# A change to a kernel

A Trainium2 kernel in Tile for eight cores. Each change is traced through the code before it is run; then its result is given, and at the end why.

## The inputs

From the reference program:

~~~python
D_MODEL = 2048
BATCH = 1
SEQ = 512
DEPTH = 1
DEC_BATCH = 1
DEC_SEQ = 1024
PAST_LEN = 128
HEAD_DIM = 64
N_HEADS_A = 16
N_KV_HEADS_A = 4
GROUP_A = N_HEADS_A // N_KV_HEADS_A
WINDOW = 128
BLOCK = 128
N_HEADS_B = 8
D_A = N_HEADS_A * HEAD_DIM
D_KV_A = N_KV_HEADS_A * HEAD_DIM
D_B = N_HEADS_B * 2 * HEAD_DIM
D_MIX = D_A + D_B
SPLIT_WIDTHS = [D_A, D_KV_A, D_KV_A, D_A, D_B, D_B, D_B, D_B]
D_IN_PROJ = sum(SPLIT_WIDTHS)
SPLIT_POINTS = [int(c) for c in np.cumsum(SPLIT_WIDTHS)[:-1]]
NUM_BUCKETS = 32
MAX_DISTANCE = 128
EPS = 1e-6
kernel_name = "hymba_swa_sink_diffattn_t5bias_encoder"
_drawn_inputs = setup_float32
def setup_float32(seed: int = 0) -> dict:
    key = jax.random.key(0)
    ks = jax.random.split(key, 13)
    f32 = jnp.float32
    return {
        "x_prompt": jax.random.normal(ks[0], (BATCH, SEQ, D_MODEL), f32),
        "x_sample": jax.random.normal(ks[1], (DEC_BATCH, DEC_SEQ, D_MODEL), f32),
        "norm_g": 1.0 + 0.05 * jax.random.normal(ks[2], (DEPTH, D_MODEL), f32),
        "w_in": jax.random.normal(ks[3], (DEPTH, D_MODEL, D_IN_PROJ), f32) * D_MODEL ** -0.5,
        "w_out": jax.random.normal(ks[4], (DEPTH, D_MIX, D_MODEL), f32) * D_MIX ** -0.5,
        "sink": 0.5 * jax.random.normal(ks[5], (DEPTH, N_HEADS_A), f32),
        "lambda_q1": 0.1 * jax.random.normal(ks[6], (DEPTH, HEAD_DIM), f32),
        "lambda_k1": 0.1 * jax.random.normal(ks[7], (DEPTH, HEAD_DIM), f32),
        "lambda_q2": 0.1 * jax.random.normal(ks[8], (DEPTH, HEAD_DIM), f32),
        "lambda_k2": 0.1 * jax.random.normal(ks[9], (DEPTH, HEAD_DIM), f32),
        "subln_g": 1.0 + 0.05 * jax.random.normal(ks[10], (DEPTH, 2 * HEAD_DIM), f32),
        "rel_bias": 0.1 * jax.random.normal(ks[11], (NUM_BUCKETS, N_HEADS_A + N_HEADS_B), f32),
        "final_g": 1.0 + 0.05 * jax.random.normal(ks[12], (D_MODEL,), f32),
    }
def setup_float32(seed=0):
    import zlib
    import numpy as np
    out = dict(_drawn_inputs(seed))
    spreads = {}
    factors = {'sink': 8.0, 'lambda_q1': 6.483, 'lambda_k2': 8.0, 'subln_g': 3.083}
    for name, (base, spread) in spreads.items():
        noise = np.random.default_rng([zlib.crc32(name.encode()), seed]).standard_normal(out[name].shape)
        drawn = base * np.exp(spread * noise) if base else spread * noise
        out[name] = __import__('jax').numpy.asarray(drawn.astype(out[name].dtype))
    for name, factor in factors.items():
        out[name] = (out[name] * factor).astype(out[name].dtype)
    return out
def setup_inputs():
    return {k: jnp.asarray(v).astype(jnp.bfloat16) for k, v in setup_float32(0).items()}
~~~

## The kernel

This version passes the check below.

~~~python
import numpy as np
import ml_dtypes
from concourse import bass, mybir
from concourse.libnrt import PhysicalAddress, get_dma_mask_from_physical, logical_to_physical_core_id
BF = mybir.dt.bfloat16
F32 = mybir.dt.float32
ACTF = mybir.ActivationFunctionType
OP = mybir.AluOpType
AX = mybir.AxisListType
GROUPS = [list(range(8))]
D = 2048
EPS = 1e-6
KB_ = 1024
def input_shard_spec():
    return {}
def _bucket(rel):
    n = abs(rel)
    if n < 8:
        b = n
    else:
        b = 15
        for lo, hi, v in ((8, 12, 8), (12, 16, 9), (16, 23, 10), (23, 32, 11), (32, 46, 12), (46, 64, 13), (64, 91, 14)):
            if lo <= n < hi:
                b = v
    return b + (16 if rel > 0 else 0)
def _consts():
    oh = np.zeros((32, 512), np.float32)
    mask = np.ones((3, 512), np.float32)
    for i in range(511):
        rel = 255 - i
        oh[_bucket(rel), i] = 1.0
        if abs(rel) > 128:
            mask[0:2, i] = 0.0
    ident = np.eye(128, dtype=np.float32)
    anti = ident[::-1].copy()
    pair = (np.arange(128)[:, None] % 32 == np.arange(128)[None, :] % 32).astype(np.float32) / D
    bf = ml_dtypes.bfloat16
    return oh.astype(bf), mask, ident.astype(bf), anti.astype(bf), pair
def kernel(tc, ins, outs):
    nc = tc.nc
    oh_np, mask_np, ident_np, anti_np, pair_np = _consts()
    c_oh = nc.inline_tensor(oh_np, name="c_oh")
    c_mask = nc.inline_tensor(mask_np, name="c_mask")
    c_id = nc.inline_tensor(ident_np, name="c_id")
    c_anti = nc.inline_tensor(anti_np, name="c_anti")
    c_pair = nc.inline_tensor(pair_np, name="c_pair")
    w_in = ins["w_in"][0]
    w_out = ins["w_out"][0]
    xs = ins["x_sample"][0]
    xp = ins["x_prompt"][0]
    u_dram = nc.dram_tensor("u_scratch", [3, 512], BF)
    pidS = nc.sync.partition_id()
    pidP = nc.gpsimd.partition_id()
    with (
        tc.sbuf_pool(name="map", bufs=1) as mp,
        tc.sbuf_pool(name="keep", bufs=1) as kp,
        tc.sbuf_pool(name="work", bufs=2) as wk,
        tc.psum_pool(name="psum", bufs=1) as ps,
    ):
        def mtile(shape, dt, name, off):
            return mp.tile(shape, dt, name=name, offset=off)
        xT = [mtile([128, 8, 8, 128], BF, f"xT{b}", b * 16 * KB_) for b in range(3)]
        Wt = mtile([128, 16, 384], BF, "Wt", 48 * KB_)
        Wg = mtile([128, 16, 512], BF, "Wg", 60 * KB_)
        xown = [mtile([128, 2, 1024], BF, f"xown{b}", (112 + 4 * b) * KB_) for b in range(3)]
        mine = [mtile([128, 8, 128], BF, f"mine{b}", (106 + 2 * b) * KB_) for b in range(3)]
        WO_OFF = [0, 4, 8, 12, 116, 120, 124, 16, 20, 24, 28, 48, 52, 56, 32, 36]
        man = tc.manual_schedule(engines={mybir.EngineType.PE, mybir.EngineType.Pool, mybir.EngineType.DVE, mybir.EngineType.Activation, mybir.EngineType.SP})
        man.__enter__()
        xsrc = [xs[0:512], xs[512:1024], xp]
        par = pidS % 2
        def load_x(b):
            rows = bass.ds((pidS // 2) * 128, 128)
            nc.sync.dma_start(out=xown[b][:, 0, :], in_=xsrc[b][rows, bass.ds(par * 1024, 1024)])
            nc.sync.dma_start(out=xown[b][:, 1, :], in_=xsrc[b][rows, bass.ds((1 - par) * 1024, 1024)])
        load_x(0)
        ident = kp.tile([128, 128], BF, name="ident")
        nc.scalar.dma_start(out=ident[:], in_=c_id[:, :])
        grow = kp.tile([8, 128], BF, name="grow")
        nc.sync.dma_start(out=grow[:], in_=ins["norm_g"][0].rearrange("(k p) -> k p", p=128)[bass.ds(par * 8, 8), :])
        w_k = w_in.rearrange("(k p) c -> p k c", p=128)
        def load_w(kg):
            sl = slice(kg * 4, kg * 4 + 4)
            o = []
            own = lambda c0: bass.ds(pidS * 128 + c0, 128)
            prs = lambda c0: bass.ds((pidS // 2) * 64 + c0, 64)
            for dst, src in ((Wt[:, sl, 0:128], own(2560)), (Wt[:, sl, 128:256], own(3584)), (Wt[:, sl, 256:384], own(0)),
                             (Wg[:, sl, 0:64], prs(1024)), (Wg[:, sl, 64:128], prs(1280)), (Wg[:, sl, 128:256], own(1536)),
                             (Wg[:, sl, 256:384], own(4608)), (Wg[:, sl, 384:512], own(5632))):
                o.append(nc.sync.dma_start(out=dst, in_=w_k[:, sl, src]))
            return o
        load_w(0)
        oh = kp.tile([32, 512], BF, name="oh")
        nc.sync.dma_start(out=oh[:], in_=c_oh[:, :])
        mask = kp.tile([3, 512], F32, name="mask")
        nc.sync.dma_start(out=mask[:], in_=c_mask[:, :])
        anti = kp.tile([128, 128], BF, name="anti")
        nc.sync.dma_start(out=anti[:], in_=c_anti[:, :])
        rb = kp.tile([32, 3], BF, name="rb")
        nc.sync.dma_start(out=rb[:, 0:2], in_=ins["rel_bias"][:, bass.ds(pidS * 2, 2)])
        nc.sync.dma_start(out=rb[:, 2:3], in_=ins["rel_bias"][:, bass.ds(pidS + 16, 1)])
        w_after = load_w(2)
        load_w(1)
        load_x(1)
        load_w(3)
        load_x(2)
        bcon = kp.tile([128, 4], BF, name="bcon")
        nc.sync.dma_start(out=bcon[:, 0:1], in_=ins["rel_bias"][15:16, bass.ds(pidS + 16, 1)].partition_broadcast(128))
        nc.sync.dma_start(out=bcon[:, 1:2], in_=ins["rel_bias"][31:32, bass.ds(pidS + 16, 1)].partition_broadcast(128))
        nc.sync.dma_start(out=bcon[:, 2:4], in_=ins["sink"][0:1, bass.ds(pidS * 2, 2)].partition_broadcast(128))
        lam4 = kp.tile([128, 4, 64], BF, name="lam4")
        for i, n in enumerate(("lambda_q1", "lambda_k1", "lambda_q2", "lambda_k2")):
            nc.sync.dma_start(out=lam4[:, i, :], in_=ins[n][0:1, :].partition_broadcast(128))
        subr = kp.tile([128, 128], BF, name="subr")
        nc.sync.dma_start(out=subr[:], in_=ins["subln_g"][0:1, :].partition_broadcast(128))
        pair = kp.tile([128, 128], F32, name="pair")
        nc.sync.dma_start(out=pair[:], in_=c_pair[:, :])
        neghalf = kp.tile([128, 1], F32, name="neghalf")
        nc.vector.memset(neghalf[:], -0.5)
        obs = [kp.tile([128, 129], F32, name=f"ob{i}") for i in range(3)]
        for i in range(3):
            nc.vector.memset(obs[i][:, 128:129], (128 * EPS) ** 0.5)
        gT = kp.tile([128, 8], F32, name="gT")
        pg = ps.tile([128, 8], BF, name="pg", tag="tp")
        nc.tensor.transpose(pg[:], grow[:], ident[0:8, 0:8])
        nc.vector.tensor_copy(gT[:], pg[:])
        mas = [kp.tile([128, 8, 2, 32], BF, name=f"ma{u}") for u in range(6)]
        cm1 = tc.collective(replica_groups=GROUPS, shared_outs=[t[:] for t in xT] + [t[:] for t in mas[:3]], sems=10)
        cc1 = cm1.__enter__()
        def hold(inst, until, why):
            tc.add_manual_dep(inst, until.name, mybir.DependencyInfo(mybir.DependencyClass.Sync, mybir.DependencyReason.DATA), reason=why)
        def prep(b):
            x2 = xown[b]
            junk = mtile([128, 1024], BF, f"junkA{b}", 124 * KB_)
            junk2 = mtile([128, 1024], BF, f"junkB{b}", 126 * KB_)
            ss = wk.tile([128, 2], F32, name=f"ss{b}", tag="ssx")
            nc.scalar.activation(junk[:], x2[:, 1, :], ACTF.Square, scale=D ** -0.5, accum_out=ss[:, 0:1])
            nc.vector.tensor_tensor_reduce(out=junk2[:], in0=x2[:, 0, :], in1=x2[:, 0, :], scale=1.0 / D, scalar=0.0,
                                           op0=OP.mult, op1=OP.add, accum_out=ss[:, 1:2])
            ms = wk.tile([128, 1], F32, name=f"ms{b}", tag="msx")
            nc.vector.tensor_scalar(ms[:], ss[:, 0:1], ss[:, 1:2], EPS, OP.add, OP.add)
            rr = wk.tile([128, 1], F32, name=f"rr{b}", tag="rrx")
            nc.gpsimd.tensor_tensor(rr[:], ms[:], neghalf[:], OP.pow)
            nc.vector.tensor_scalar(x2[:, 0, :], x2[:, 0, :], rr[:], None, OP.mult)
            for q in range(2):
                pt = ps.tile([128, 4, 128], BF, name=f"pt{b}{q}", tag="st" if b == 0 else "tp", bufs=2 if b == 0 else 1)
                for k in range(4):
                    kk = 4 * q + k
                    nc.tensor.transpose(pt[:, k, :], x2[:, 0, kk * 128:kk * 128 + 128], ident[:])
                st_ = 2 if b == 0 and q == 0 else 4
                for k0 in range(0, 4, st_):
                    kk = 4 * q + k0
                    ev = nc.vector.tensor_tensor(mine[b][:, kk:kk + st_, :], pt[:, k0:k0 + st_, :],
                                                 gT[:, kk:kk + st_].unsqueeze(2).broadcast_to([128, st_, 128]), OP.mult)
                if b == 0 and q == 1:
                    hold(w_after[0].ins, ev.ins, "weights behind the first gather")
            if b > 0:
                gather(b, ((0, 4, 2 * b + 1), (4, 8, 2 * b + 2)))
        def gather(b, pieces, after=None):
            incs = []
            for lo, hi, q in pieces:
                incs.append(cc1.remote_dma_broadcast_einops(xT[b][:, :, lo:hi, :], mine[b][:, lo:hi, :], remote_sem=cc1.sems[q],
                                                            repeat="R p k f -> S p R k f"))
                if after is not None:
                    hold(cc1.triggers[-1].ins, after.ins, "second half behind the weights")
            for (lo, hi, q), inc in zip(pieces, incs):
                cc1.wait_inc(cc1.sems[q], inc, acquire=[xT[b][:, :, lo:hi, :]])
        prep(0)
        gather(0, ((0, 2, 0), (2, 4, 1)))
        E = kp.tile([128, 3, 384], BF, name="E")
        Hk = kp.tile([128, 3, 384], BF, name="Hk")
        def u_table():
            pu = ps.tile([3, 512], F32, name="pu", tag="tp")
            nc.tensor.matmul(pu[:], lhsT=rb[:], rhs=oh[:], start=True, stop=True)
            uf = kp.tile([3, 512], F32, name="uf")
            nc.scalar.activation(uf[:], pu[:], ACTF.Exp)
            ub = kp.tile([3, 512], BF, name="ub")
            nc.vector.tensor_tensor(ub[:], uf[:], mask[:], OP.mult)
            nc.gpsimd.dma_start(out=u_dram[:, :], in_=ub[:])
        def hk_load():
            for h in range(3):
                base = u_dram[h:h + 1, 0:384]
                src = bass.AP(tensor=base.tensor, offset=base.offset, ap=[[1, 128], [1, 384]])
                nc.gpsimd.dma_start(out=Hk[:, h, :], in_=src)
        def e_tables():
            for h in range(3):
                pe = ps.tile([128, 384], F32, name=f"pe{h}", tag="tp")
                nc.tensor.matmul(pe[:], lhsT=anti[:], rhs=Hk[:, h, :], start=True, stop=True)
                nc.vector.tensor_copy(E[:, h, :], pe[:])
        SEQ = [(0, 1024), (1024, 512)]
        qA = kp.tile([128, 1536], BF, name="qA")
        qB = kp.tile([128, 1536], BF, name="qB")
        kB = kp.tile([128, 1536], BF, name="kB")
        kA = kp.tile([128, 1536], BF, name="kA")
        vv = kp.tile([128, 12, 194], BF, name="vv")
        g2 = kp.tile([128, 12, 256], BF, name="g2")
        nc.gpsimd.memset(vv[:, :, 64:65], 1.0)
        nc.gpsimd.memset(vv[:, :, 193:194], 1.0)
        SLOT = {"qB": 0, "kB": 128, "qA": 256}
        QK = {"qA": qA, "qB": qB, "kB": kB}
        KORD = [0, 1, 2, 3, 8, 9, 10, 11, 4, 5, 6, 7, 12, 13, 14, 15]
        def mm_T(acc, b, nm, k):
            nc.tensor.matmul(acc, lhsT=Wt[:, k, SLOT[nm]:SLOT[nm] + 128], rhs=xT[b][:, k // 8:8:2, k % 8, :], start=(k == KORD[0]), stop=(k == KORD[-1]))
        def mm_tok(acc, b, i, k):
            nc.tensor.matmul(acc, lhsT=xT[b][:, 2 * i + k // 8, k % 8, :], rhs=Wg[:, k, :], start=(k == KORD[0]), stop=(k == KORD[-1]))
        def ev_T(acc, b, nm):
            nc.scalar.copy(QK[nm][:, b * 512:b * 512 + 512], acc)
        def ev_tok(acc, b, i):
            t = b * 4 + i
            th = wk.tile([128, 2, 128], F32, name=f"th{t}", tag="th")
            gsrc = acc[:, 0:512].rearrange("p (s c) -> p s c", s=2)[:, :, 128:256]
            nc.scalar.activation(th[:], gsrc, ACTF.Tanh, scale=0.5)
            nc.vector.scalar_tensor_tensor(g2[:, t, :].rearrange("p (s c) -> p s c", s=2), th[:], 1.0, gsrc, OP.add, OP.mult)
            nc.gpsimd.tensor_tensor(g2[:, t, 128:256], g2[:, t, 128:256], sub4[:], OP.mult)
            kd = wk.tile([128, 2, 64], BF, name=f"kd{t}", tag="kd", bufs=4)
            nc.vector.tensor_copy(kd[:], acc[:, 0:64].unsqueeze(1).broadcast_to([128, 2, 64]))
            nc.vector.tensor_copy(vv[:, t, 0:64], acc[:, 64:128])
            nc.vector.tensor_copy(vv[:, t, 65:193], acc[:, 256:384])
            KD[t] = kd
        KD = {}
        def tr_k(t):
            kd = KD[t]
            pk = ps.tile([128, 128], BF, name=f"pk{t}", tag="tp")
            nc.tensor.transpose(pk[:], kd[:].rearrange("p a d -> p (a d)"), ident[:])
            nc.vector.tensor_copy(kA[:, t * 128:t * 128 + 128], pk[:])
        PB = {}
        PBOFF = [76, 80, 84, 88, 92, 96, 100, 112]
        def b_scores(s, kb, q0):
            t0, n = SEQ[s]
            nb = n // 128
            if q0 == 0:
                if s == 1:
                    PB[s, kb] = mtile([128, 2, 512], BF, f"PBp{kb}", (104 + 2 * kb) * KB_)
                else:
                    PB[s, kb] = mtile([128, 2, 1024], BF, f"PBs{kb}", PBOFF[kb] * KB_)
            pb = PB[s, kb]
            if True:
                st = ps.tile([128, 2, 512], F32, name=f"stB{s}{kb}{q0}", tag="st", bufs=2)
                for c in range(2):
                    nc.tensor.matmul(st[:, c, :], lhsT=kB[64 * c:64 * c + 64, t0 + kb * 128:t0 + kb * 128 + 128],
                                     rhs=qB[64 * c:64 * c + 64, t0 + q0:t0 + q0 + 512], start=True, stop=True)
                a, z = q0 // 128, q0 // 128 + 4
                segs = [(a, min(z, kb - 1), bconf[:, 1:2]), (max(a, kb - 1), min(z, kb + 2), None), (max(a, kb + 2), z, bconf[:, 0:1])]
                for lo, hi, bias in segs:
                    if lo >= hi:
                        continue
                    o = pb[:, :, lo * 128:hi * 128]
                    i_ = st[:, :, lo * 128 - q0:hi * 128 - q0]
                    if bias is None:
                        nc.scalar.activation(o, i_, ACTF.Exp, scale=0.125)
                        j0 = (lo - kb + 1) * 128
                        w = (hi - lo) * 128
                        nc.vector.tensor_tensor(o, o, E[:, 2:3, j0:j0 + w].broadcast_to([128, 2, w]), OP.mult)
                    else:
                        nc.scalar.activation(o, i_, ACTF.Exp, scale=0.125, bias=bias)
        PA = {}
        def a_scores(s, kb):
            t0, n = SEQ[s]
            nb = n // 128
            lo, hi = max(0, kb - 1), min(nb, kb + 2)
            w = (hi - lo) * 128
            j0 = (lo - kb + 1) * 128
            st = ps.tile([128, 2, 512], F32, name=f"stA{s}{kb}", tag="st", bufs=2)
            for h in range(2):
                nc.tensor.matmul(st[:, h, 0:w], lhsT=kA[64 * h:64 * h + 64, t0 + kb * 128:t0 + kb * 128 + 128],
                                 rhs=qA[64 * h:64 * h + 64, t0 + lo * 128:t0 + hi * 128], start=True, stop=True)
            pa = wk.tile([128, 2, 384], BF, name=f"PA{s}{kb}", tag="PA", bufs=8)
            PA[s, kb] = (pa, lo)
            nc.scalar.activation(pa[:, :, 0:w], st[:, :, 0:w], ACTF.Exp, scale=0.125)
            nc.vector.tensor_tensor(pa[:, :, 0:w], pa[:, :, 0:w], E[:, 0:2, j0:j0 + w], OP.mult)
        def new_mT(u):
            return wk.tile([128, 8, 2, 32], BF, name=f"mT{u}", tag="mT", bufs=3)
        MX = {}
        def pv_block(s, qb, tag="pv"):
            t0, n = SEQ[s]
            nb = n // 128
            t = t0 // 128 + qb
            nbuf = 1 if tag == "pv" else 2
            if tag == "st":
                pv = ps.tile([128, 2, 512], F32, name=f"pv{t}", tag=tag, bufs=2)[:, 0, :]
            else:
                pv = ps.tile([128, 512], F32, name=f"pv{t}", tag=tag, bufs=nbuf)
            kbs = list(range(max(0, qb - 1), min(nb, qb + 2)))
            for h in range(2):
                for kb in kbs:
                    pa, lo = PA[s, kb]
                    j = (qb - lo) * 128
                    nc.tensor.matmul(pv[:, 129 * h:129 * h + 65], lhsT=pa[:, h, j:j + 128], rhs=vv[:, t0 // 128 + kb, 0:65],
                                     start=(kb == kbs[0]), stop=(kb == kbs[-1]))
            for c in range(2):
                for kb in range(nb):
                    nc.tensor.matmul(pv[:, 194 + 129 * c:323 + 129 * c], lhsT=PB[s, kb][:, c, qb * 128:qb * 128 + 128],
                                     rhs=vv[:, t0 // 128 + kb, 65:194], start=(kb == 0), stop=(kb == nb - 1))
            rc = wk.tile([128, 4], F32, name=f"rc{t}", tag="rc", bufs=4)
            nc.vector.tensor_tensor(rc[:], pv[:, 64:452:129], es4[:], OP.add)
            nc.vector.reciprocal(rc[:], rc[:])
            nc.vector.tensor_tensor(rc[:], rc[:], mul4[:], OP.mult)
            t1 = wk.tile([128, 128], F32, name=f"t1{t}", tag="t1")
            nc.scalar.activation(t1[:], pv[:, 194:322], ACTF.Copy, scale=rc[:, 2:3])
            ob = obs[t % 3]
            nc.vector.scalar_tensor_tensor(ob[:, 0:128], pv[:, 323:451], rc[:, 3:4], t1[:], OP.mult, OP.add)
            mx = wk.tile([128, 256], BF, name=f"mx{t}", tag="mx")
            for h in range(2):
                nc.vector.scalar_tensor_tensor(mx[:, 64 * h:64 * h + 64], pv[:, 129 * h:129 * h + 64], rc[:, h:h + 1],
                                               g2[:, t, 64 * h:64 * h + 64], OP.mult, OP.mult)
            oj = wk.tile([128, 129], BF, name=f"oj{t}", tag="oj")
            sB = wk.tile([128, 1], F32, name=f"sB{t}", tag="sB", bufs=4)
            nc.scalar.activation(oj[:], ob[:], ACTF.Square, scale=128 ** -0.5, accum_out=sB[:])
            rB = wk.tile([128, 1], F32, name=f"rB{t}", tag="rB", bufs=4)
            nc.gpsimd.tensor_tensor(rB[:], sB[:], neghalf[:], OP.pow)
            MX[t] = (mx, ob, rB)
        def tr_m(t, mT):
            mx, ob, rB = MX[t]
            nc.vector.scalar_tensor_tensor(mx[:, 128:256], ob[:, 0:128], rB[:], g2[:, t, 128:256], OP.mult, OP.mult)
            pm = ps.tile([128, 2, 128], BF, name=f"pm{t}", tag="tp")
            for a in range(2):
                nc.tensor.transpose(pm[:, a, :], mx[:, 128 * a:128 * a + 128], ident[:])
            qi = t % 2
            nc.vector.tensor_copy(mT[:, 4 * qi:4 * qi + 4, :, :].rearrange("p s a t -> p a s t"),
                                  pm[:].rearrange("p a (s t) -> p a s t", s=4))
        def a2a(u, mT):
            cc, sem = (cc1, 7 + u) if u < 3 else (CC2[0], 3 + u)
            inc = cc.remote_dma_broadcast_einops(mas[u][:], mT[:], remote_sem=cc.sems[sem], rearrange="R p S a t -> S p R a t")
            cc.wait_inc(cc.sems[sem], inc, acquire=[mas[u][:]])
        CC2 = []
        accs = []
        accs.append(ps.tile([128, 512], F32, name="ip0", tag="mm", bufs=2))
        accs.append(ps.tile([128, 512], F32, name="ip1", tag="mm", bufs=2))
        s0 = ps.tile([128, 2, 512], F32, name="ip2", tag="st", bufs=2)
        s1 = ps.tile([128, 2, 512], F32, name="ip3", tag="st", bufs=2)
        a6 = ps.tile([128, 512], F32, name="ip6", tag="pv")
        views = [accs[0][:], accs[1][:], s0[:, 0, :], s0[:, 1, :], s1[:, 0, :], s1[:, 1, :], a6[:]]
        for j, k in enumerate(KORD):
            for i, nm in enumerate(("qB", "kB", "qA")):
                mm_T(views[i], 0, nm, k)
            for i in range(4):
                mm_tok(views[3 + i], 0, i, k)
            if j == 0:
                u_table()
                gather(0, ((4, 8, 2),), w_after[4])
                hk_load()
            if j == 10:
                prep(1)
        prep(2)
        fgb = kp.tile([128, 512], BF, name="fgb")
        xres = kp.tile([128, 6, 512], BF, name="xres")
        def out_consts():
            for j in range(4):
                hs = slice(32 * j, 32 * j + 32)
                cs = slice(512 * j, 512 * j + 512)
                nc.sync.dma_start(out=fgb[hs, :], in_=ins["final_g"][cs].unsqueeze(0).partition_broadcast(32))
                nc.sync.dma_start(out=xres[hs, 0:4, :], in_=xs.rearrange("(u t) c -> t u c", u=4)[bass.ds(pidS * 32, 32), :, cs])
                nc.sync.dma_start(out=xres[hs, 4:6, :], in_=xp.rearrange("(u t) c -> t u c", u=2)[bass.ds(pidS * 32, 32), :, cs])
        out_consts()
        bconf = kp.tile([128, 2], F32, name="bconf")
        nc.vector.tensor_copy(bconf[:], bcon[:, 0:2])
        es4 = kp.tile([128, 4], F32, name="es4")
        nc.vector.memset(es4[:], 0.0)
        nc.scalar.activation(es4[:, 0:2], bcon[:, 2:4], ACTF.Exp)
        lj = kp.tile([128, 64], F32, name="lj")
        ls = kp.tile([128, 2], F32, name="ls")
        for i in range(2):
            nc.vector.tensor_tensor_reduce(out=lj[:], in0=lam4[:, 2 * i, :], in1=lam4[:, 2 * i + 1, :], scale=1.0, scalar=0.0,
                                           op0=OP.mult, op1=OP.add, accum_out=ls[:, i:i + 1])
        nc.scalar.activation(ls[:], ls[:], ACTF.Exp)
        mul4 = kp.tile([128, 4], F32, name="mul4")
        nc.vector.memset(mul4[:, 0:2], 0.5)
        nc.vector.memset(mul4[:, 2:3], 1.0)
        nc.vector.tensor_tensor(mul4[:, 3:4], ls[:, 1:2], ls[:, 0:1], OP.subtract)
        nc.vector.tensor_scalar(mul4[:, 3:4], mul4[:, 3:4], -0.2, None, OP.add)
        sub4 = kp.tile([128, 128], BF, name="sub4")
        nc.vector.tensor_scalar(sub4[:], subr[:], 0.4, None, OP.mult)
        man.__exit__(None, None, None)
        for i, nm in enumerate(("qB", "kB", "qA")):
            ev_T(views[i], 0, nm)
        for i in range(4):
            ev_tok(views[3 + i], 0, i)
        w_ok = w_out.rearrange("(k p) c -> p k c", p=128)
        WO = {}
        def load_wo(lo, hi):
            t = mtile([128, hi - lo, 2048], BF, f"wo{lo}", WO_OFF[lo] * KB_)
            nc.sync.dma_start(out=t[:], in_=w_ok[:, lo:hi, :])
            for kc in range(lo, hi):
                WO[kc] = t[:, kc - lo, :]
        def groups(b):
            out = []
            def half(box, mk, one, fin, hf):
                def go():
                    if hf == 0:
                        box.append(mk())
                    for k in KORD[8 * hf:8 * hf + 8]:
                        one(box[0][:], k)
                    if hf == 1:
                        fin(box[0][:])
                return go
            for nm in ("kB", "qB", "qA"):
                box = []
                mk = lambda nm=nm: ps.tile([128, 512], F32, name=f"ac{nm}{b}", tag="mm", bufs=2)
                for hf in range(2):
                    out.append(half(box, mk, lambda a, k, nm=nm: mm_T(a, b, nm, k), lambda a, nm=nm: ev_T(a, b, nm), hf))
            for i in range(4):
                box = []
                mk = lambda i=i: ps.tile([128, 512], F32, name=f"at{b}{i}", tag="mm", bufs=2)
                for hf in range(2):
                    out.append(half(box, mk, lambda a, k, i=i: mm_tok(a, b, i, k), lambda a, i=i: ev_tok(a, b, i), hf))
            return out
        def run(groups_, fills):
            for i, g in enumerate(groups_):
                g()
                for f in fills.get(i, ()):
                    f()
        B = lambda s, kb, q0=0: (lambda: b_scores(s, kb, q0))
        A = lambda s, kb: (lambda: a_scores(s, kb))
        TK = lambda t: (lambda: tr_k(t))
        run(groups(1), {
            0: [TK(0)],
            1: [e_tables, TK(1), B(0, 0)],
            2: [TK(2), B(0, 1)],
            3: [TK(3), B(0, 2)],
            4: [B(0, 3)],
            5: [A(0, 0), B(0, 0, 512)],
            6: [A(0, 1), B(0, 1, 512)],
            7: [B(0, 2, 512), A(0, 2)],
            8: [TK(4), B(0, 3, 512)],
            9: [B(0, 4), A(0, 3)],
            10: [TK(5), B(0, 4, 512), B(0, 5)],
            11: [B(0, 5, 512), A(0, 4)],
            12: [TK(6), B(0, 6), B(0, 6, 512)],
            13: [A(0, 5), B(0, 7), B(0, 7, 512)],
        })
        load_wo(0, 2)
        load_wo(2, 4)
        load_wo(4, 7)
        load_wo(7, 9)
        load_wo(9, 11)
        mTs = [new_mT(u) for u in range(6)]
        PV = lambda s, qb, tag="pv": (lambda: pv_block(s, qb, tag))
        TM = lambda t, mT: (lambda: tr_m(t, mT))
        def SEND(b, mT):
            return lambda: a2a(b, mT)
        run(groups(2), {
            0: [TK(7), A(0, 6), PV(0, 0)],
            1: [A(0, 7)],
            2: [TM(0, mTs[0]), PV(0, 1)],
            3: [PV(0, 2)],
            4: [TM(1, mTs[0]), SEND(0, mTs[0])],
            5: [TM(2, mTs[1]), PV(0, 3), lambda: load_wo(11, 14)],
            6: [B(1, 0), PV(0, 4)],
            7: [TM(3, mTs[1]), SEND(1, mTs[1]), B(1, 1)],
            8: [TM(4, mTs[2]), PV(0, 5), TK(8)],
            9: [A(1, 0), B(1, 2)],
            10: [TM(5, mTs[2]), SEND(2, mTs[2]), PV(0, 6), TK(9)],
            11: [B(1, 3), A(1, 1)],
            12: [TM(6, mTs[3]), PV(0, 7), TK(10)],
            13: [A(1, 2)],
        })
        load_wo(14, 15)
        load_wo(15, 16)
        YOFF = [40, 60, 68, 76, 84, 92]
        YA = [mtile([128, 8, 512], BF, f"yall{u}", YOFF[u] * KB_) for u in range(6)]
        PY = {}
        def op_part(u, lo, hi):
            if lo == 0:
                PY[u] = ps.tile([128, 512], F32, name=f"py{u}", tag="mm", bufs=2)
            py, ma = PY[u], mas[u]
            for kc in range(lo, hi):
                a, r = kc // 8, kc % 8
                for j in range(4):
                    nc.tensor.matmul(py[32 * j:32 * j + 32, :], lhsT=ma[:, r, a, :], rhs=WO[kc][:, j * 512:j * 512 + 512],
                                     start=(kc == 0), stop=(kc == 15), tile_position=(0, 32 * j))
        FIN = {}
        def op_fin(u):
            py = PY[u]
            z = wk.tile([128, 512], F32, name=f"z{u}", tag="z")
            zj = wk.tile([128, 512], BF, name=f"zj{u}", tag="zj")
            zs = wk.tile([128, 1], F32, name=f"zs{u}", tag="zs")
            nc.vector.tensor_tensor(z[:], py[:], xres[:, u, :], OP.add)
            nc.scalar.activation(zj[:], z[:], ACTF.Square, accum_out=zs[:])
            FIN[u] = (z, zs)
        ZR = {}
        def op_out(u):
            z, zs = FIN[u]
            pz = ps.tile([128, 1], F32, name=f"pz{u}", tag="tp")
            nc.tensor.matmul(pz[:], lhsT=pair[:], rhs=zs[:], start=True, stop=True)
            zr = wk.tile([128, 1], F32, name=f"zr{u}", tag="zr")
            zm = wk.tile([128, 1], F32, name=f"zm{u}", tag="zm")
            nc.vector.tensor_scalar(zm[:], pz[:], EPS, None, OP.add)
            nc.gpsimd.tensor_tensor(zr[:], zm[:], neghalf[:], OP.pow)
            ZR[u] = zr
        def op_send(u):
            z, zr = FIN[u][0], ZR[u]
            y = wk.tile([128, 512], BF, name=f"y{u}", tag="y")
            nc.vector.scalar_tensor_tensor(y[:], z[:], zr[:], fgb[:], OP.mult, OP.mult)
            yall = YA[u]
            cc = CC2[0]
            o = outs[1][0][u * 256:u * 256 + 256] if u < 4 else outs[0][0][(u - 4) * 256:(u - 4) * 256 + 256]
            if True:
                for arm in tc.SwitchCoreId([mybir.EngineType.Pool, mybir.EngineType.SP], n=256):
                    rank = arm.logical % 8
                    node = arm.node_id_4 & 1
                    first = arm.logical % 128 - rank
                    phys = [logical_to_physical_core_id(first + r, node, trn_type="TRN2") for r in range(8)]
                    to = PhysicalAddress.from_phys(phys[0])
                    cc.remote_dma(yall[:, rank, :], y[:], remote_sem=cc.sems[u], pid=to.pnc, routing_id=to.rid,
                                  dma_engine_mask=get_dma_mask_from_physical(phys[rank], phys[0]))
                    if rank == 0:
                        total = sum(bin(get_dma_mask_from_physical(p, phys[0])).count("1") for p in phys)
                        cc.wait_inc(cc.sems[u], total, acquire=[yall[:]])
                        for j in range(4):
                            nc.sync.dma_start(out=o.rearrange("(r t) c -> t r c", t=32)[:, :, j * 512:j * 512 + 512], in_=yall[32 * j:32 * j + 32, :, :])
        cm1.__exit__(None, None, None)
        cm2 = tc.collective(replica_groups=GROUPS, shared_outs=[t[:] for t in YA] + [t[:] for t in mas[3:]], sems=9)
        CC2.append(cm2.__enter__())
        man = tc.manual_schedule(engines={mybir.EngineType.PE, mybir.EngineType.Pool, mybir.EngineType.DVE, mybir.EngineType.Activation, mybir.EngineType.SP})
        man.__enter__()
        OP_ = lambda u, lo: (lambda: op_part(u, lo, lo + 2))
        FI = lambda u: (lambda: op_fin(u))
        OU = lambda u: (lambda: op_out(u))
        OS = lambda u: (lambda: op_send(u))
        run([OP_(u, lo) for u in range(6) for lo in range(0, 16, 2)], {
            0: [TM(7, mTs[3]), SEND(3, mTs[3])],
            2: [TK(11)],
            3: [PV(1, 0)],
            4: [A(1, 3)],
            6: [PV(1, 1, "st")],
            8: [FI(0)],
            10: [TM(8, mTs[4]), PV(1, 2)],
            12: [OU(0)],
            13: [TM(9, mTs[4]), SEND(4, mTs[4]), PV(1, 3, "st")],
            15: [OS(0)],
            16: [FI(1)],
            17: [TM(10, mTs[5])],
            19: [OU(1)],
            20: [TM(11, mTs[5]), SEND(5, mTs[5])],
            22: [OS(1)],
            24: [FI(2)],
            27: [OU(2)],
            30: [OS(2)],
            32: [FI(3)],
            35: [OU(3)],
            38: [OS(3)],
            40: [FI(4)],
            43: [OU(4)],
            46: [OS(4)],
            47: [FI(5), OU(5), OS(5)],
        })
        man.__exit__(None, None, None)
        cm2.__exit__(None, None, None)
~~~

## The check

Each version is built for the chip and then run in the instruction-level simulator with its race detector on. The run must end, and the outputs must be finite and agree with the reference within bounds. A version can fail by a data race, a semaphore race, a deadlock, NaN or inf, wrong values, a read of memory that it has not written, or a refusal by the build. The simulator fills memory that was never written with NaN and refuses most reads of bytes that still belong to an earlier tile. Tile gives a tile its slot at its first write; tiles of one tag take their slots in the order in which the code first writes them, while other ready work may be reordered; a deadlock over slots is found when the kernel is built. The race detector takes semaphore waits and drains, with what follows from them, as order. Queue order serves between TensorE's matmuls and transposes, except in the row-tile case below; on another engine it does not order a compute instruction's write after an earlier compute instruction's read, whatever the distance. It also counts as data races, when nothing orders them, two engines on one PSUM bank and 32-partition quadrant, reads included; two matmuls from different row tiles of one tiling mode into one bank and quadrant; and two Pool instructions in which different Q7 cores both read or both write the same 16 partitions, the cores being counted from each operand's start partition. A wait on an engine's compute instruction covers its earlier compute instructions. Most reads of SBUF or PSUM bytes last written under another tensor's name are refused, padding included.

## Change 1, to the kernel above

~~~diff
--- before.py
+++ after.py
@@ -11,6 +11,8 @@
 D = 2048
 EPS = 1e-6
 KB_ = 1024
+L_MIN, L_MAX = 1e-20, 1e20
+B_MIN, B_MAX = 2e-9, 5e8
 def input_shard_spec():
     return {}
 def _bucket(rel):
@@ -35,10 +37,15 @@
     anti = ident[::-1].copy()
     pair = (np.arange(128)[:, None] % 32 == np.arange(128)[None, :] % 32).astype(np.float32) / D
     bf = ml_dtypes.bfloat16
-    return oh.astype(bf), mask, ident.astype(bf), anti.astype(bf), pair
+    ohr = np.zeros_like(oh)
+    ohr[:, :511] = oh[:, 510::-1]
+    amask = np.zeros((3, 512), np.float32)
+    amask[mask == 0] = -1e30
+    amask[:, :511] = amask[:, 510::-1]
+    return oh.astype(bf), mask, ident.astype(bf), anti.astype(bf), pair, ohr.astype(bf), amask
 def kernel(tc, ins, outs):
     nc = tc.nc
-    oh_np, mask_np, ident_np, anti_np, pair_np = _consts()
+    oh_np, mask_np, ident_np, anti_np, pair_np, ohr_np, amask_np = _consts()
     c_oh = nc.inline_tensor(oh_np, name="c_oh")
     c_mask = nc.inline_tensor(mask_np, name="c_mask")
     c_id = nc.inline_tensor(ident_np, name="c_id")
@@ -48,7 +55,10 @@
     w_out = ins["w_out"][0]
     xs = ins["x_sample"][0]
     xp = ins["x_prompt"][0]
+    c_ohr = nc.inline_tensor(ohr_np, name="c_ohr")
+    c_amask = nc.inline_tensor(amask_np, name="c_amask")
     u_dram = nc.dram_tensor("u_scratch", [3, 512], BF)
+    u2_dram = nc.dram_tensor("u2_scratch", [3, 512], BF)
     pidS = nc.sync.partition_id()
     pidP = nc.gpsimd.partition_id()
     with (
@@ -90,9 +100,9 @@
                 o.append(nc.sync.dma_start(out=dst, in_=w_k[:, sl, src]))
             return o
         load_w(0)
-        oh = kp.tile([32, 512], BF, name="oh")
+        oh = mtile([32, 512], BF, "oh", 92 * KB_)
         nc.sync.dma_start(out=oh[:], in_=c_oh[:, :])
-        mask = kp.tile([3, 512], F32, name="mask")
+        mask = mtile([3, 512], F32, "mask", 93 * KB_)
         nc.sync.dma_start(out=mask[:], in_=c_mask[:, :])
         anti = kp.tile([128, 128], BF, name="anti")
         nc.sync.dma_start(out=anti[:], in_=c_anti[:, :])
@@ -169,12 +179,26 @@
         gather(0, ((0, 2, 0), (2, 4, 1)))
         E = kp.tile([128, 3, 384], BF, name="E")
         Hk = kp.tile([128, 3, 384], BF, name="Hk")
+        ok3 = kp.tile([3, 1], F32, name="ok3")
+        okp = kp.tile([128, 1], F32, name="okp")
+        allok = kp.tile([128, 8, 1], F32, name="allok")
+        flag = kp.tile([1, 1], mybir.dt.int32, name="flag")
+        lall = kp.tile([128, 12, 4], F32, name="lall")
+        ones = kp.tile([128, 1], F32, name="ones")
+        def in_range(out, v, lo, hi, nm, a=None):
+            p, f = v.shape[0], v.free_size()
+            if a is None:
+                a = wk.tile([p, f], F32, name=f"ra{nm}", tag=f"ra{nm}", bufs=1)
+            nc.vector.tensor_scalar(a[:], v, lo, None, OP.is_ge)
+            nc.vector.scalar_tensor_tensor(a[:], v, hi, a[:], OP.is_le, OP.mult)
+            nc.vector.tensor_reduce(out, a[:], AX.X, OP.min)
         def u_table():
             pu = ps.tile([3, 512], F32, name="pu", tag="tp")
             nc.tensor.matmul(pu[:], lhsT=rb[:], rhs=oh[:], start=True, stop=True)
-            uf = kp.tile([3, 512], F32, name="uf")
+            uf = mtile([3, 512], F32, "uf", 95 * KB_)
             nc.scalar.activation(uf[:], pu[:], ACTF.Exp)
-            ub = kp.tile([3, 512], BF, name="ub")
+            in_range(ok3[:], uf[:], B_MIN, B_MAX, "u", mtile([3, 512], F32, "rau", 98 * KB_))
+            ub = mtile([3, 512], BF, "ub", 97 * KB_)
             nc.vector.tensor_tensor(ub[:], uf[:], mask[:], OP.mult)
             nc.gpsimd.dma_start(out=u_dram[:, :], in_=ub[:])
         def hk_load():
@@ -291,9 +315,11 @@
                 for kb in range(nb):
                     nc.tensor.matmul(pv[:, 194 + 129 * c:323 + 129 * c], lhsT=PB[s, kb][:, c, qb * 128:qb * 128 + 128],
                                      rhs=vv[:, t0 // 128 + kb, 65:194], start=(kb == 0), stop=(kb == nb - 1))
+            nc.vector.tensor_tensor(lall[:, t, :], pv[:, 64:452:129], es4[:], OP.add)
+            pv_tail(t, pv)
+        def pv_tail(t, pv):
             rc = wk.tile([128, 4], F32, name=f"rc{t}", tag="rc", bufs=4)
-            nc.vector.tensor_tensor(rc[:], pv[:, 64:452:129], es4[:], OP.add)
-            nc.vector.reciprocal(rc[:], rc[:])
+            nc.vector.reciprocal(rc[:], lall[:, t, :])
             nc.vector.tensor_tensor(rc[:], rc[:], mul4[:], OP.mult)
             t1 = wk.tile([128, 128], F32, name=f"t1{t}", tag="t1")
             nc.scalar.activation(t1[:], pv[:, 194:322], ACTF.Copy, scale=rc[:, 2:3])
@@ -319,7 +345,7 @@
             nc.vector.tensor_copy(mT[:, 4 * qi:4 * qi + 4, :, :].rearrange("p s a t -> p a s t"),
                                   pm[:].rearrange("p a (s t) -> p a s t", s=4))
         def a2a(u, mT):
-            cc, sem = (cc1, 7 + u) if u < 3 else (CC2[0], 3 + u)
+            cc, sem = (cc1, 7 + u) if u < 3 and not CC2 else (CC2[-1], 6 + u)
             inc = cc.remote_dma_broadcast_einops(mas[u][:], mT[:], remote_sem=cc.sems[sem], rearrange="R p S a t -> S p R a t")
             cc.wait_inc(cc.sems[sem], inc, acquire=[mas[u][:]])
         CC2 = []
@@ -492,7 +518,7 @@
             y = wk.tile([128, 512], BF, name=f"y{u}", tag="y")
             nc.vector.scalar_tensor_tensor(y[:], z[:], zr[:], fgb[:], OP.mult, OP.mult)
             yall = YA[u]
-            cc = CC2[0]
+            cc = CC2[-1]
             o = outs[1][0][u * 256:u * 256 + 256] if u < 4 else outs[0][0][(u - 4) * 256:(u - 4) * 256 + 256]
             if True:
                 for arm in tc.SwitchCoreId([mybir.EngineType.Pool, mybir.EngineType.SP], n=256):
@@ -509,7 +535,7 @@
                         for j in range(4):
                             nc.sync.dma_start(out=o.rearrange("(r t) c -> t r c", t=32)[:, :, j * 512:j * 512 + 512], in_=yall[32 * j:32 * j + 32, :, :])
         cm1.__exit__(None, None, None)
-        cm2 = tc.collective(replica_groups=GROUPS, shared_outs=[t[:] for t in YA] + [t[:] for t in mas[3:]], sems=9)
+        cm2 = tc.collective(replica_groups=GROUPS, shared_outs=[t[:] for t in YA] + [t[:] for t in mas[3:]] + [allok[:]], sems=13)
         CC2.append(cm2.__enter__())
         man = tc.manual_schedule(engines={mybir.EngineType.PE, mybir.EngineType.Pool, mybir.EngineType.DVE, mybir.EngineType.Activation, mybir.EngineType.SP})
         man.__enter__()
@@ -517,6 +543,18 @@
         FI = lambda u: (lambda: op_fin(u))
         OU = lambda u: (lambda: op_out(u))
         OS = lambda u: (lambda: op_send(u))
+        def check_local():
+            nc.vector.memset(ones[:], 1.0)
+            in_range(okp[:], lall[:].rearrange("p t m -> p (t m)"), 1e20, 1e30, "l")
+            nc.vector.tensor_tensor(okp[0:3, :], okp[0:3, :], ok3[:], OP.mult)
+            inc = CC2[0].remote_dma_broadcast_einops(allok[:], okp[:], remote_sem=CC2[0].sems[12], repeat="R p f -> S p R f")
+            CC2[0].wait_inc(CC2[0].sems[12], inc, acquire=[allok[:]])
+        def check_all():
+            oks = wk.tile([128, 1], F32, name="oks", tag="oks", bufs=1)
+            nc.vector.tensor_reduce(oks[:], allok[:].rearrange("p r f -> p (r f)"), AX.X, OP.add)
+            pf = ps.tile([1, 1], F32, name="pf", tag="tp")
+            nc.tensor.matmul(pf[:], lhsT=oks[:], rhs=ones[:], start=True, stop=True)
+            nc.vector.tensor_scalar(flag[:], pf[:], 1023.5, None, OP.is_lt)
         run([OP_(u, lo) for u in range(6) for lo in range(0, 16, 2)], {
             0: [TM(7, mTs[3]), SEND(3, mTs[3])],
             2: [TK(11)],
@@ -533,6 +571,8 @@
             19: [OU(1)],
             20: [TM(11, mTs[5]), SEND(5, mTs[5])],
             22: [OS(1)],
+            23: [check_local],
+            33: [check_all],
             24: [FI(2)],
             27: [OU(2)],
             30: [OS(2)],
@@ -546,3 +586,85 @@
         })
         man.__exit__(None, None, None)
         cm2.__exit__(None, None, None)
+        unsafe = nc.values_load(flag[0:1, 0:1], min_val=0, max_val=1)
+        with tc.If(unsafe != 0):
+            ohr = mtile([32, 512], BF, "ohr", 92 * KB_)
+            nc.sync.dma_start(out=ohr[:], in_=c_ohr[:, :])
+            amask = mtile([3, 512], F32, "amask", 93 * KB_)
+            nc.sync.dma_start(out=amask[:], in_=c_amask[:, :])
+            pu = ps.tile([3, 512], F32, name="pu2", tag="tp")
+            nc.tensor.matmul(pu[:], lhsT=rb[:], rhs=ohr[:], start=True, stop=True)
+            ub = mtile([3, 512], BF, "ub2", 95 * KB_)
+            nc.vector.tensor_tensor(ub[:], pu[:], amask[:], OP.add)
+            nc.sync.dma_start(out=u2_dram[:, :], in_=ub[:])
+            Hk2 = mtile([128, 3, 384], BF, "Hk2", 96 * KB_)
+            Fb = mtile([128, 3, 384], F32, "Fb", 108 * KB_)
+            for h in range(3):
+                base = u2_dram[h:h + 1, 0:384]
+                nc.sync.dma_start(out=Hk2[:, h, :], in_=bass.AP(tensor=base.tensor, offset=base.offset, ap=[[1, 128], [1, 384]]))
+            for h in range(3):
+                pe = ps.tile([128, 384], F32, name=f"pf{h}", tag="tp")
+                nc.tensor.matmul(pe[:], lhsT=anti[:], rhs=Hk2[:, h, :], start=True, stop=True)
+                nc.vector.tensor_copy(Fb[:, h, :], pe[:])
+            sinkf = mtile([128, 2], F32, "sinkf", 113 * KB_)
+            nc.vector.tensor_copy(sinkf[:], bcon[:, 2:4])
+            sc = mtile([128, 1024], F32, "sc", 100 * KB_)
+            pp = mtile([128, 1024], BF, "pp", 104 * KB_)
+            ppT = mtile([128, 8, 128], BF, "ppT", 106 * KB_)
+            def safe_block(s, qb):
+                t0, n = SEQ[s]
+                nb, t = n // 128, t0 // 128 + qb
+                qs = slice(t0 + qb * 128, t0 + qb * 128 + 128)
+                pv = ps.tile([128, 512], F32, name=f"spv{t}", tag="pv")
+                for m in range(4):
+                    is_a, i = m < 2, m % 2
+                    rows = slice(64 * i, 64 * i + 64)
+                    st = ps.tile([128, 2, 512], F32, name=f"sst{t}{m}", tag="st", bufs=2)
+                    stf = st[:].rearrange("p a f -> p (a f)")
+                    a, z = max(0, qb - 1), min(nb, qb + 2)
+                    lo, hi = (a, z) if is_a else (0, nb)
+                    q_, k_ = (qA, kA) if is_a else (qB, kB)
+                    for f0 in range(lo * 128, hi * 128, 512):
+                        f1 = min(f0 + 512, hi * 128)
+                        nc.tensor.matmul(stf[:, f0 - lo * 128:f1 - lo * 128], lhsT=q_[rows, qs], rhs=k_[rows, t0 + f0:t0 + f1], start=True, stop=True)
+                    w = (hi - lo) * 128
+                    cs = lambda x, y: slice((x - lo) * 128, (y - lo) * 128)
+                    nc.vector.scalar_tensor_tensor(sc[:, cs(a, z)], stf[:, cs(a, z)], 0.125,
+                                                   Fb[:, i if is_a else 2, (a - qb + 1) * 128:(z - qb + 1) * 128], OP.mult, OP.add)
+                    for x, y, col in ((lo, a, 0), (z, hi, 1)):
+                        if x < y:
+                            nc.vector.tensor_scalar(sc[:, cs(x, y)], stf[:, cs(x, y)], 0.125, bconf[:, col:col + 1], OP.mult, OP.add)
+                    mx_ = wk.tile([128, 2], F32, name=f"smx{t}{m}", tag="smx")
+                    nc.vector.tensor_reduce(mx_[:, 0:1], sc[:, 0:w], AX.X, OP.max)
+                    if is_a:
+                        nc.vector.tensor_tensor(mx_[:, 0:1], mx_[:, 0:1], sinkf[:, i:i + 1], OP.max)
+                    nc.vector.tensor_scalar(mx_[:, 0:1], mx_[:, 0:1], -1.0, None, OP.mult)
+                    nc.scalar.activation(pp[:, 0:w], sc[:, 0:w], ACTF.Exp, bias=mx_[:, 0:1], accum_out=lall[:, t, m:m + 1])
+                    if is_a:
+                        nc.scalar.activation(mx_[:, 1:2], sinkf[:, i:i + 1], ACTF.Exp, bias=mx_[:, 0:1])
+                        nc.vector.tensor_tensor(lall[:, t, m:m + 1], lall[:, t, m:m + 1], mx_[:, 1:2], OP.add)
+                    for kb in range(lo, hi):
+                        pt = ps.tile([128, 128], BF, name=f"spt{t}{m}{kb}", tag="tp")
+                        nc.tensor.transpose(pt[:], pp[:, cs(kb, kb + 1)], ident[:])
+                        nc.vector.tensor_copy(ppT[:, kb - lo, :], pt[:])
+                    vs = slice(0, 65) if is_a else slice(65, 194)
+                    off = 129 * i + (0 if is_a else 194)
+                    for kb in range(lo, hi):
+                        nc.tensor.matmul(pv[:, off:off + vs.stop - vs.start], lhsT=ppT[:, kb - lo, :], rhs=vv[:, t0 // 128 + kb, vs],
+                                         start=(kb == lo), stop=(kb == hi - 1))
+                pv_tail(t, pv)
+            cm3 = tc.collective(replica_groups=GROUPS, shared_outs=[x[:] for x in YA] + [x[:] for x in mas], sems=12)
+            CC2.append(cm3.__enter__())
+            for u in range(6):
+                mT = new_mT(10 + u)
+                for qi in range(2):
+                    t = 2 * u + qi
+                    safe_block(0 if t < 8 else 1, t % 8)
+                    tr_m(t, mT)
+                a2a(u, mT)
+            for u in range(6):
+                op_part(u, 0, 16)
+                op_fin(u)
+                op_out(u)
+                op_send(u)
+            cm3.__exit__(None, None, None)
~~~

### Trace

1. The hunks, in order.
   - `L_MIN`, `L_MAX`, `B_MIN` and `B_MAX` are new constants.
   - `_consts` also returns `ohr` [32,512] and `amask` [3,512].
   - There are two inline tensors and a DRAM scratch `u2_dram` [3,512].
   - `oh` moves to map offset 92 KiB and `mask` to 93 KiB.
   - New keep tiles are `ok3`, `okp`, `allok`, `flag`, `lall` and `ones`. `in_range` is a new helper.
   - `uf` moves to 95 KiB, `ub` to 97 KiB, and `rau` sits at 98 KiB.
   - `pv_block` writes `lall[:, t, :]` and hands the rest to `pv_tail`.
   - `a2a` and `op_send` take `CC2[-1]`, and the a2a semaphore is 6+u. The second collective has 13 semaphores and shares `allok`.
   - `check_local` runs at trip 23 and `check_all` at trip 33.
   - At the end come `values_load(flag)` and an `If` with a safe attention path. It has new map tiles at 92 to 114 KiB, a third collective over `YA` and `mas`, and a second output pass.

2. Reversed tables. Forward, `u[i]` belongs to rel = 255-i. `ohr[:, :511] = oh[:, 510::-1]` gives rel = i-255. With the anti-identity, `Fb[p, j] = u2[127-p+j]`, so rel = j-128-p. For query p and key column j starting at block qb-1 that is key minus query, as wanted. `amask` is reversed the same way. Far keys before the window take `bconf` column 0 (bucket 15), and later ones column 1 (bucket 31). Values are right here.

3. Early map tiles. `oh` is 1 KiB at 92, `mask` 2 KiB at 93, `uf` 2 KiB at 95, `ub` 1 KiB at 97 and `rau` 2 KiB at 98 to 100. Do they meet a live neighbour? `Wg` ends at 76, `mine[0]` starts at 106, and `PBs4` (92 to 96) and `PBs5` (96 to 100) are first written in `groups(1)`. All accessors of the five early tiles are in `u_table` or before it, which is traced at j == 0. No later code names them. Closed.

4. `lall`. `pv_block` fills column group t for t = 0 to 11. The last block is PV(1,3) at trip 13, and `check_local` comes at 23. All 48 columns are written. `es4` is zero in columns 2 and 3, so adding it is harmless. `reciprocal(rc[:], lall[:, t, :])` reads the same sum as before.

5. The thresholds. `in_range(okp[:], ..., 1e20, 1e30, "l")` does not use `L_MIN` or `L_MAX`. Denominators here are sums of exponentials over at most 1024 keys with moderate scores, far below 1e20, so the minimum is 0. `okp` is 0 on every core, the `allok` sum is 0, and `is_lt 1023.5` gives `flag` = 1. The `If` body is therefore taken on every core, and the safe path must be right by itself. In any case the build schedules that body whatever the flag.

6. Semaphores. In cm2, outputs use 0 to 5, `a2a` for u = 3, 4, 5 uses 9, 10, 11, and `check_local` uses 12, so 13 suffice. In cm3, outputs use 0 to 5 and `a2a` uses 6 to 11, so 12 suffice. For u < 3 in the main path `CC2` is still empty, so `cc1` with 7+u holds. Indices close.

7. `check_all`. `oks` as lhsT [128,1] and `ones` [128,1] give [1,1] in PSUM. VectorE reads that and writes an int32 in SBUF. `check_local` writes `ones` first. Legal operands.

8. PSUM in `safe_block`. Head 0 uses pv columns 0 to 65, head 1 129 to 194, the B halves 194 to 323 and 323 to 452. Each group completes before the next starts on TensorE, so one group's `start=True` clears no open group. Can the row tiles 0 and 64 of the score matmuls meet in a bank? Each m has its own `st` tile, and within one m the rows are the same, so no. `stf` is read only over the w columns that were written.

9. Map tiles inside the `If`, in KiB:
   - `ohr` 92 to 93, `amask` 93 to 95, `ub2` 95 to 96, `Hk2` 96 to 98.25;
   - `sc` 100 to 104, `pp` 104 to 106, `ppT` 106 to 108;
   - `Fb` 108 to 112.5, `sinkf` at 113.

   The WO tiles still needed lie at 0 to 32, 32 to 40, 48 to 60 and 116 to 128, so none is touched. `PBp` (104 to 112) and `PBs7` (112 to 116) have no later accessor.

10. What of `YA`? `YOFF = [40, 60, 68, 76, 84, 92]` and each tile is 8*512*2 = 8 KiB, so `YA[5]` holds 92 to 100. It is used in cm2 by `op_send(5)` at trip 47. Is it finished before `ohr`? It is not: cm3 lists `shared_outs=[x[:] for x in YA]`, and the second `op_send(5)` does `cc.remote_dma(yall[:, rank, :], ...)`, waits with `acquire=[yall[:]]` and reads `yall[32 * j:32 * j + 32, :, :]`. These use the same tile objects; no new `mtile` is made for the second pass.

11. Consequence. A tile's release depends on all its accessors, so `YA[5]` is released only after the accesses in cm3. `ohr` gets its place at 92 KiB at its first write, `nc.sync.dma_start(out=ohr[:], in_=c_ohr[:, :])`, which needs the bytes of `YA[5]` free. `amask`, `ub2` and `Hk2` need the same tile released.

12. Could the cm3 accesses of `YA[5]` go first, so that the wait ends? The second `op_send(5)` sends `y`, from `z`, from the matmul on `mas[5]`. That comes from `a2a(5, mT)`, from `tr_m`, from `safe_block`, which reads `Fb`. `Fb` comes from `Hk2`, from `u2_dram`, from `ub2`, from the matmul with `rhs=ohr[:]`. So `ohr` waits for the release of `YA[5]`, and that release waits for a chain that begins with `ohr`. Reordering cannot break a data chain. It is a cycle over slots, found when the kernel is built.

13. The same question for the other retained tiles. `YA[0]` to `YA[4]` end at 92, and none of the new tiles lies below 92. `mas`, `xres`, `fgb`, `vv`, `g2`, `qA`, `kA`, `qB` and `kB` are in the keep pool. The only overlap with a tile named later is `YA[5]`.

14. Weighing. The arithmetic of the safe path, its semaphore indices and its banks close. The forced flag in step 5 only makes the branch run. The cycle of steps 10 to 12 does not depend on timing and is met before any simulation. The remaining doubt is how strictly the build treats explicit offsets as slots. The forecast is a deadlock over the 92 KiB region, reported by the build.

Verdict before the run: it deadlocks (chance of passing: 14 in 100).

### Result

The version deadlocked.

~~~text
concourse.bass_interp.DeadlockException: Deadlock detected!
Tile ohr_4567 (needed by I-4568, InstDMACopy from kernel.py::592) is waiting for a slot of tag 'offset=94208 bytes=1024 bufs=1 align_bytes=32' of pool 'map' (bufs=1); live tiles on the bytes of that tag's free slots: yall5_1407.
Tile amask_4569 (needed by I-4570, InstDMACopy from kernel.py::594) is waiting for a slot of tag 'offset=95232 bytes=2048 bufs=1 align_bytes=32' of pool 'map' (bufs=1); live tiles on the bytes of that tag's free slots: yall5_1407.
Tile sst02_4635 (needed by I-4636, InstMatmult from kernel.py::629) is waiting for a slot of tag 'st' of pool 'psum' (bufs=2); all of that tag's slots are held by sst00_4599, sst01_4617.
If the tiles on a line above must be live at the same time, raise bufs= for their tag or give some of them another tag.
If tiles on the same bytes must be live at the same time, give one of them other bytes, for example with offset= or a larger ring window.
Core 0, ins I-4572, InstMatmult from kernel.py::596 deadlocked waiting for instruction I-4568, InstDMACopy from kernel.py::592 to complete in instruction I-4572
Core 0, ins I-4574, InstTensorTensor from kernel.py::598 deadlocked waiting for instruction I-4570, InstDMACopy from kernel.py::594 to complete in instruction I-4574
Core 0, ins I-4574, InstTensorTensor from kernel.py::598 deadlocked waiting for instruction I-4572, InstMatmult from kernel.py::596 to complete in instruction I-4574
Core 0, ins I-4575, InstDMACopy from kernel.py::599 deadlocked waiting for instruction I-4574, InstTensorTensor from kernel.py::598 to complete in instruction I-4575
Core 0, ins I-4578, InstDMACopy from kernel.py::604 deadlocked waiting for instruction I-4575, InstDMACopy from kernel.py::599 to complete in instruction I-4578
Core 0, ins I-4579, InstDMACopy from kernel.py::604 deadlocked waiting for instruction I-4575, InstDMACopy from kernel.py::599 to complete in instruction I-4579
[cut]
~~~

## Trying a fix

Steps 10 to 12 found it: yall5_1407 holds 92 to 100 KiB, covering ohr_4567 at offset 94208 and amask_4569 at 95232. ub2 and Hk2 overlap it too. The sst02_4635 line follows: its slots await reads needing Fb. Bytes 100 to 107 are free until safe_block.

~~~diff
--- before.py
+++ after.py
@@ -589,14 +589,14 @@
         unsafe = nc.values_load(flag[0:1, 0:1], min_val=0, max_val=1)
         with tc.If(unsafe != 0):
-            ohr = mtile([32, 512], BF, "ohr", 92 * KB_)
+            ohr = mtile([32, 512], BF, "ohr", 100 * KB_)
             nc.sync.dma_start(out=ohr[:], in_=c_ohr[:, :])
-            amask = mtile([3, 512], F32, "amask", 93 * KB_)
+            amask = mtile([3, 512], F32, "amask", 101 * KB_)
             nc.sync.dma_start(out=amask[:], in_=c_amask[:, :])
             pu = ps.tile([3, 512], F32, name="pu2", tag="tp")
             nc.tensor.matmul(pu[:], lhsT=rb[:], rhs=ohr[:], start=True, stop=True)
-            ub = mtile([3, 512], BF, "ub2", 95 * KB_)
+            ub = mtile([3, 512], BF, "ub2", 103 * KB_)
             nc.vector.tensor_tensor(ub[:], pu[:], amask[:], OP.add)
             nc.sync.dma_start(out=u2_dram[:, :], in_=ub[:])
-            Hk2 = mtile([128, 3, 384], BF, "Hk2", 96 * KB_)
+            Hk2 = mtile([128, 3, 384], BF, "Hk2", 104 * KB_)
             Fb = mtile([128, 3, 384], F32, "Fb", 108 * KB_)
             for h in range(3):
~~~

The four tiles fill 100 to 106.25 KiB, clear of YA[5] and Fb. Their last uses come before or at the pf matmuls, while sc, pp and ppT are first written afterwards, from Fb, so the new overlap follows the data chain. No total grows. The risk is a second fault in the forced safe path: the third collective reuses YA and mas inside the If, and nothing there has been simulated yet. Chance of passing: 62 in 100.

The patched version passed the check.

The run confirms that the four moved tiles find free bytes and that nothing behind the cycle fails the check; the patched version was not run on a chip. The patch cures the fault and keeps the whole change. It adds one order: the first write of `pp` now waits for all three matmuls that read `Hk2`. The thresholds `1e20, 1e30` remain, with `L_MIN` and `L_MAX` unused.

## Why change 1 failed

The deciding rule is that a tile holds its bytes until its last access, or, if it is written before an `If` and used inside it, until that `If` ends, and of overlapping tiles placed by offset, the later one's first write waits for that. The message shows it applied to explicit offsets; the second use of `YA[5]` comes from the code. Before the change `YA[5]` had only its cm2 use, and no tile was placed on its bytes after it.

On a chip. The build stops while the instructions are being ordered, so no program exists and nothing reaches a chip.

On a chip. The build stops while the instructions are being ordered, so no program exists and nothing reaches a chip.

The trace in hindsight. The forecast was right. Steps 10 to 12 decided it and hold. The message names the holder of the bytes and prints the first links of the chain, from the `ohr` load to the loads of `Hk2`; the second use under cm3 is read from the code. The message also settles the doubt in step 14 on how the build treats explicit offsets.

The passing run of the patched version agrees with the closing judgement in step 14 that the arithmetic, the semaphore indices and the banks of the safe path close, as far as the check exercises them. Step 5 rests on an estimate of score size, not on printed values, and no output shown says whether the branch was taken.

To carry over. When a late branch reuses tile objects from earlier code, count each such tile's bytes as occupied until that branch ends, and check every new fixed-offset tile in that branch against them. A new tile written in that branch on those bytes cannot get them, whether or not that tile's last use depends on the new one: the wait is a deadlock.
